# A change to a kernel

A Trainium2 kernel in Tile. Each change is traced through the code before it is run; then its result is given, and at the end why.

## The inputs

From the reference program:

~~~python
D_MODEL = 1024
BATCH = 1
SEQ = 1024
DEPTH = 1
MEM_LEN = 256
CHUNK = 128
SG_GROUPS = 8
SG_GROUP_DIM = 64
SG_WIDTH = SG_GROUPS * SG_GROUP_DIM
MLA_HEADS = 8
MLA_NOPE = 64
MLA_ROPE = 32
MLA_V = 64
MLA_QK = MLA_NOPE + MLA_ROPE
MLA_Q_RANK = 384
MLA_KV_RANK = 256
MLA_WIDTH = MLA_HEADS * MLA_V
MEM_HEADS = 4
MEM_HEAD_DIM = 128
MEM_WIDTH = MEM_HEADS * MEM_HEAD_DIM
N_BRANCH = 3
D_FF = 2816
ROPE_BASE = 10000.0
EPS = 1e-6
Q_BLOCK = 128
NEG = -1e30
COL_U = 0
COL_V = COL_U + SG_WIDTH
COL_CQ = COL_V + SG_WIDTH
COL_CKV = COL_CQ + MLA_Q_RANK
COL_KR = COL_CKV + MLA_KV_RANK
COL_QM = COL_KR + MLA_ROPE
COL_GATE = COL_QM + MEM_WIDTH
IN_COLS = COL_GATE + N_BRANCH * D_MODEL
kernel_name = "hybrid_gated_sgu_mla_memxattn_macaron"
_drawn_inputs = setup_inputs
def setup_inputs(seed: int = 0) -> dict:
    key = jax.random.key(seed)
    ks = iter(jax.random.split(key, 40))
    def nrm(shape, scale):
        return jax.random.normal(next(ks), shape, jnp.float32) * scale
    def gain(n):
        return 1.0 + nrm((DEPTH, n), 0.05)
    L = DEPTH
    d = D_MODEL
    x = nrm((BATCH, SEQ, d), 1.0)
    mem = nrm((BATCH, MEM_LEN, d), 1.0)
    offset = jax.random.randint(next(ks), (BATCH, 1), 0, 1024, dtype=jnp.int32)
    positions = offset + jnp.arange(SEQ, dtype=jnp.int32)[None, :]
    return {
        "x": x,
        "mem": mem,
        "positions": positions,
        "ffn1_norm": gain(d),
        "ffn1_w_gu": nrm((L, d, 2 * D_FF), d ** -0.5),
        "ffn1_w_down": nrm((L, D_FF, d), D_FF ** -0.5),
        "mix_norm": gain(d),
        "w_in": nrm((L, d, IN_COLS), d ** -0.5),
        "b_gate": nrm((L, N_BRANCH * d), 0.02),
        "sg_ln_g": gain(SG_WIDTH),
        "sg_ln_b": nrm((L, SG_WIDTH), 0.02),
        "sg_w": nrm((L, SG_GROUPS, CHUNK, CHUNK), 0.5 * CHUNK ** -0.5),
        "sg_b": 1.0 + nrm((L, SG_GROUPS, CHUNK), 0.1),
        "mla_cq_norm": gain(MLA_Q_RANK),
        "mla_w_uq": nrm((L, MLA_Q_RANK, MLA_HEADS * MLA_QK), MLA_Q_RANK ** -0.5),
        "mla_ckv_norm": gain(MLA_KV_RANK),
        "mla_w_ukv": nrm((L, MLA_KV_RANK, MLA_HEADS * (MLA_NOPE + MLA_V)), MLA_KV_RANK ** -0.5),
        "mla_q_norm": gain(MLA_QK),
        "mla_k_norm": gain(MLA_QK),
        "mem_norm": gain(d),
        "mem_w_kv": nrm((L, d, 2 * MEM_WIDTH), d ** -0.5),
        "mem_q_norm": gain(MEM_HEAD_DIM),
        "mem_k_norm": gain(MEM_HEAD_DIM),
        "w_branch_a": nrm((L, SG_WIDTH, d), SG_WIDTH ** -0.5),
        "w_branch_b": nrm((L, MLA_WIDTH, d), MLA_WIDTH ** -0.5),
        "w_branch_c": nrm((L, MEM_WIDTH, d), MEM_WIDTH ** -0.5),
        "w_out": nrm((L, d, d), d ** -0.5),
        "ffn2_norm": gain(d),
        "ffn2_w_gu": nrm((L, d, 2 * D_FF), d ** -0.5),
        "ffn2_w_down": nrm((L, D_FF, d), D_FF ** -0.5),
    }
def setup_inputs(seed=0):
    import zlib
    import numpy as np
    out = dict(_drawn_inputs(seed))
    spreads = {}
    factors = {'ffn1_norm': 2.752,
     'b_gate': 8.0,
     'sg_ln_g': 53.845,
     'sg_ln_b': 200.0,
     'mla_cq_norm': 8.0,
     'mla_ckv_norm': 8.0,
     'mla_q_norm': 8.0,
     'mla_k_norm': 8.0,
     'mem_norm': 8.0,
     'mem_q_norm': 8.0,
     'mem_k_norm': 8.0,
     'ffn2_norm': 3.354,
     'sg_b': 8.0}
    for name, (base, spread) in spreads.items():
        noise = np.random.default_rng([zlib.crc32(name.encode()), seed]).standard_normal(out[name].shape)
        drawn = base * np.exp(spread * noise) if base else spread * noise
        out[name] = __import__('jax').numpy.asarray(drawn.astype(out[name].dtype))
    for name, factor in factors.items():
        out[name] = (out[name] * factor).astype(out[name].dtype)
    return out
~~~

## The kernel

This version passes the check below. Parts that the changes do not touch are left out, as marked.

~~~python
from contextlib import ExitStack, nullcontext
import concourse.bass as bass
import concourse.tile as tile
from concourse import mybir
from concourse._compat import with_exitstack
from concourse.masks import make_identity
F32 = mybir.dt.float32
F32R = mybir.dt.float32r
BF16 = mybir.dt.bfloat16
I32 = mybir.dt.int32
ACT = mybir.ActivationFunctionType
ALU = mybir.AluOpType
AXX = mybir.AxisListType.X
P = 128
D = 1024
S = 1024
DT = D // P
NT = S // P
F = 2816
FT = F // P
SGW = 512
SGG = 8
H = 8
NOPE = 64
ROPE = 32
QK = NOPE + ROPE
VD = 64
QR = 384
KVR = 256
MH = 4
MD = 128
ML = 256
# ... lines 33 to 40 left out
RW = (LW + SGW) // 2
RSQRT = 1573622528.0
class Kernel:
    def __init__(self, ctx, tc, a, out):
        self.tc, self.nc, self.a, self.out, self.last, self.hold, self.queue = tc, tc.nc, a, out, None, None, None
# ... lines 46 to 50 left out
        self.wp = pool("wp")
        self.tp = pool("tp")
        self.ps = pool("ps", 1, space=bass.MemoryType.PSUM)
        self.dram = pool("dram", 1, space=bass.MemoryType.DRAM)
    def h4(self, dt=F32):
        return self.hp.tile([P, 2, 512], dt, name="h4", tag="h", bufs=16)
    def hrows(self):
        t = [[self.h4(F32R) for _ in range(2)] for _ in range(DT // 2)]
        return [tuple(x[:, d % 2] for x in t[d // 2]) for d in range(DT)]
    def x4(self, dt=F32):
        return self.xp.tile([P, 2, 512], dt, name="x4", tag="x", bufs=10)
    def split_pair(self, room=None):
        return tuple((room or self.x4)(F32R).rearrange("p a w -> p (a w)") for _ in range(2))
    def raw(self):
        return self.wp.tile([P, D], F32, name="raw", tag="raw", bufs=3)
    def wide(self, tag):
        return self.wp.tile([P, D], F32R, name=tag, tag=tag, bufs=5)
    def row(self):
        return self.tp.tile([P, 512], F32, name="t", tag="t", bufs=6)
    def fetch(self, src, rooms=()):
        n, width = src.shape[1:]
        per, rooms = D // width, list(rooms)
        for k0 in range(0, n, per):
            m = min(per, n - k0)
            raw = rooms.pop(0)().rearrange("p a w -> p (a w)") if rooms else self.raw()
            raw = raw[:, :m * width]
            i = self.nc.sync.dma_start(raw, src[:, k0:k0 + m, :].rearrange("p k w -> p (k w)"))
            if self.queue is not None:
                self.after(i, self.queue)
            yield m, width, raw
    def load(self, src, tiles=None, **kw):
        return self.convert(self.fetch(src), tiles, **kw)
    def convert(self, fetched, tiles=None, pool=()):
        out, at = [], 0
        for m, width, raw in fetched:
            hi, lo = tiles() if tiles else (self.wide("whi"), self.wide("wlo"))
# ... lines 87 to 92 left out
    def parts(self, n):
        return [slice(i * 512 // n, (i + 1) * 512 // n) for i in range(n)]
# ... lines 95 to 98 left out
    def banks(self, name):
        return self.tc.tile_pool(name=name, bufs=1, space=bass.MemoryType.PSUM)
    def bank(self):
        return self.ps.tile([P, 512], F32, name="bank", tag="b", bufs=4)
    def split(self, hi, lo, src, eng=None):
        i = self.nc.scalar.copy(hi, src)
        if self.hold is not None:
            self.after(i, self.hold)
        return (eng or self.nc.vector).tensor_tensor(lo, src, hi.bitcast(F32), op=ALU.subtract)
# ... lines 108 to 115 left out
    def mm3(self, out, s, m, first, last, **kw):
        mmul = self.nc.tensor.matmul
        i = mmul(out, s[0], m[0], start=first, stop=False, **kw)
        mmul(out, s[0], m[1], start=False, stop=False, **kw)
        self.last = mmul(out, s[1], m[0], start=False, stop=last, **kw)
        return i
# ... lines 122 to 175 left out
        for _ in range(9):
# ... lines 177 to 186 left out
    def late_constants(self):
        nc, a, const = self.nc, self.a, self.const
        def load(name, shape):
            t = const.tile(shape, F32, name="c_" + name)
            nc.sync.dma_start(t, a[name])
            return t
# ... lines 193 to 215 left out
    def rope_tables(self, rope_g, pos_i, inv):
        nc, a, const, tc = self.nc, self.a, self.const, self.tc
        half = ROPE // 2
# ... lines 219 to 226 left out
        room = [self.row().rearrange("p (k t f) -> p k t f", k=4, t=NT) for _ in range(2)]
# ... lines 228 to 249 left out
        for key, unit in (("h", 2**22), ("m", 2**11), ("i", 1)):
            c = Fraction(unit) / (2 * pi)
            c -= round(c)
            hi = Fraction(round(c * 2**12), 2**12)
# ... lines 254 to 285 left out
    def rotate(self, eng, dst, src, tabs, shape, behind=None):
        half = ROPE // 2
# ... lines 288 to 293 left out
        rows, n = [self.row() for _ in range(2)], shape[-2] * shape[-1] * (shape[1] if nd == 4 else 1)
        dims = "p (t h f) -> p t h f" if nd == 4 else "p (t f) -> p t f"
        r = [rows[i // 2][:, i % 2 * n:(i % 2 + 1) * n].rearrange(dims, f=half, t=shape[1]) for i in range(4)]
        for y, x, c in zip(r, (x1, x2, x2, x1), (c1, s2, c2, s1)):
# ... lines 298 to 300 left out
        eng.tensor_tensor(o1, r[0], r[1], op=ALU.subtract)
        eng.tensor_tensor(o2, r[2], r[3], op=ALU.add)
    def norm_feed(self, acc, x, w, eng=None, late=False):
        sq = self.row()[:, :w]
        i = self.nc.scalar.activation(sq, x, ACT.Square)
        if late:
            self.after(i, self.last)
        if acc is None:
            return sq
        (eng or self.nc.vector).tensor_tensor(acc, acc, sq, op=ALU.add)
        return acc
    def token_sums(self, acc, late=False, bank=None, more=()):
        n = acc.shape[-1] // P
        b = (bank or self.bank)()[:, :n]
        for t in range(n):
            for m, x in enumerate((acc, *more)):
                i = self.nc.tensor.matmul(
                    b[:, t:t + 1], x[:, t * P:(t + 1) * P], self.ones, start=m == 0, stop=m == len(more))
                if late and t == m == 0:
# ... lines 320 to 331 stand in the diff
                    self.after(i, self.last)
            nc.vector.tensor_reduce(
                out[:, t0 * parts:(t0 + m) * parts],
                b[:, :m * P].rearrange("p (x d) -> p x d", d=P // parts), axis=AXX, op=ALU.add)
        self.final = i
        return out
    def norm_scale(self, r, late=False, bank=None):
        n = r.shape[-1]
        b = (bank or self.bank)()
        for t in range(n):
            i = self.nc.tensor.transpose(
                b[:, t * P:(t + 1) * P], r[:, t:t + 1].to_broadcast([P, P]), self.ident)
            if late and t == 0:
                self.after(i, self.last)
        self.final = i
        return b[:, :n * P]
    def after(self, i, first):
        self.tc.add_manual_dep(
            i.ins, first.ins.name,
            mybir.DependencyInfo(mybir.DependencyClass.NoSync, mybir.DependencyReason.DATA),
            reason="order on the engine")
    def norm_put(self, hi, lo, x, g, scale):
# ... lines 354 to 366 left out
    def qkv(self, lat, asides, p1):
        nc, a, tc = self.nc, self.a, self.tc
        half = ROPE // 2
# ... lines 370 to 373 left out
        with tc.tile_pool(name="qkvp", bufs=1) as p:
# ... lines 375 to 431 left out
    def branches(self, br, yt, sink):
# ... lines 433 to 435 left out
        def weights(d):
            if d not in w:
                self.queue = self.sig_mark
                x = self.load(a["w_branch"][br, d // 2])
                self.queue = None
                w[d // 2 * 2], w[d // 2 * 2 + 1] = x[:4], x[4:]
        weights(0)
        yield
        for n, (dt, hf) in enumerate(steps):
            for d, _ in steps[n:n + 2]:
                weights(d)
            sig = self.row()
# ... lines 448 to 452 left out
    def branch_pairs(self, br, yt, more, room, steps, sink):
        nc, a, w, t = self.nc, self.a, {}, {}
        for dt, hf in steps:
            if dt not in w:
                x = self.load(a["w_branch"][br, dt // 2])
                w[dt], w[dt + 1] = x[:4], x[4:]
            if dt not in t:
                t[dt] = [x() for x in ((self.x4, room) if room else (self.x4,) if dt % 2 == 0 else ())]
                for x, src in zip(t[dt], (self.sig[br * DT + dt], more[dt])):
                    nc.sync.dma_start(x, src)
            x = [x[:, hf] for x in t[dt]]
            for src in (self.sig[br * DT + dt], more[dt])[len(x):]:
                x.append(self.row())
                nc.sync.dma_start(x[-1], src[:, hf])
            sig, m = x
            b = self.bank()
            self.branch(b, w[dt], yt, hf)
            nc.vector.tensor_tensor(sig, sig, b, op=ALU.mult)
            nc.gpsimd.tensor_tensor(sig, sig, m, op=ALU.add)
            sink(dt, hf, t[dt][0] if room else sig)
            yield
    def branch(self, ps, wb, yt, hf):
        for j in range(4):
            self.mm3(ps, wb[j], tuple(x[:, hf * 512:hf * 512 + 512] for x in yt[j]), j == 0, j == 3)
# ... lines 477 to 495 left out
            def split(hf):
                vs[hf] = v8("v_hi", hf), v8("v_lo", hf)
                for i, v in enumerate(rows[hf]):
                    self.v_mark = self.split(*(x[:, 2 * i:2 * i + 2] for x in vs[hf]), v)
# ... lines 500 to 562 left out
        ts = [self.wide(n).bitcast(F32) for n in ("whi", "wlo")]
        for t, src in zip(ts, srcs):
# ... lines 565 to 569 left out
        nc.gpsimd.tensor_tensor(ts[0], ts[0], ts[1], op=ALU.add)
        yield ts[0]
    def rounded(self, src, dst, scaled=None):
        nc = self.nc
        hi, lo = self.wide("whi"), self.wide("wlo")
        n = src.shape[1] * src.shape[2]
        hi, lo = hi[:, :n], lo[:, :n]
# ... lines 577 to 585 left out
    def parts_of(self, src, width, room=None):
        n = src.shape[-1]
        ts = [t[:, :n] for t in (room() if room else (self.wide("whi"), self.wide("wlo")))]
# ... lines 589 to 593 left out
        jobs = [self.rounded(self.a["mem_w_kv"][g][:, 2 * c:2 * c + 2], self.wkv[g, c])
                for g in range(2) for c in range(4)]
# ... lines 596 to 607 left out
        when = {}
        for first, some in ((0, jobs), (1, small)):
# ... lines 610 to 629 left out
        v, row = self.nc.vector, self.row()
# ... lines 631 to 635 left out
        half = lambda o: slice(o * P // 2, (o + 1) * P // 2)
# ... lines 637 to 654 left out
        ts = [[self.h4(F32R) for _ in range(2)] for _ in range(2)]
        for t, src in zip(ts, self.mrows):
# ... lines 657 to 661 left out
        def product(w):
            ps = self.mm()
            for d in range(DT):
                for i in range(2):
                    s = tuple(x[d][:, i * P:(i + 1) * P] for x in mt)
                    self.mm3(ps[:, i], s, w[d], d == 0, d == DT - 1)
            return ps
        ps = product(w + self.mem_weights(0, [None], 3))
# ... lines 670 to 675 left out
        ps = product(w)
# ... lines 677 to 688 left out
        for c, room in enumerate(rooms):
# ... lines 690 to 698 left out
        for ts, src in zip(qs, self.mq):
# ... lines 700 to 764 left out
        for _ in filler:
# ... lines 766 to 772 left out
    def attention(self, products):
        nc, tc = self.nc, self.tc
        for _ in range(11):
# ... lines 776 to 788 left out
        with tc.tile_pool(name="att", bufs=1) as p:
# ... lines 790 to 835 left out
            def turn(h, j):
                prs, out = st[h, j], []
                for c in range(j + 1):
                    if c % 2 == 0:
                        hi, lo = (self.wide(n).rearrange("p (c q) -> p c q", c=2) for n in ("whi", "wlo"))
                    b = self.bank()
                    order = (2 * c + 1, 2 * c)
                    for s, kk in enumerate(order):
                        for t in range(2):
                            if kk <= 2 * j + t:
                                at = (2 * s + t) * P
# ... lines 847 to 855 left out
            def value(h, j):
# ... lines 857 to 870 left out
                if h % 2 and j % 2:
# ... lines 872 to 884 left out
                    cols = slice((j - 1) * 2 * P, (j + 1) * 2 * P)
# ... lines 886 to 908 left out
    def mixer(self, lat):
# ... lines 910 to 914 left out
        md, mc = dt([DT, P, 2, 512], "md"), dt([DT, P, 2, 512], "mc")
        def asides():
            lat.turn(1)
            self.mem_t = self.mem_rows()
            yield
            pair = lambda: self.split_pair(self.h4)
            self.mem_w = self.mem_weights(0, [pair] * 3)
            yield
        def sink_a(d, f, sig, ps):
            nc.vector.tensor_tensor(sig, sig, ps, op=ALU.mult)
            nc.sync.dma_start(md[d][:, f], sig)
        def sink_c(d, f, rows):
            if f:
                nc.sync.dma_start(mc[d], rows)
        with tc.tile_pool(name="pv", bufs=1) as self.pv:
            half = ROPE // 2
            for hf in range(2):
                t = slice(hf * 4, hf * 4 + 4)
                self.rotate(
                    nc.gpsimd, lat.krr[:, t], lat.kr[:, t], [x[:, t] for x in self.rope["k"]], [P, NT // 2, half])
            with tc.tile_pool(name="q1", bufs=1) as p1:
                last = self.qkv(lat, asides(), p1)
                with tc.tile_pool(name="sgu", bufs=1) as p:
                    yc = self.sgu(lat.v, p, sink_a, last)
# ... lines 939 to 970 stand in the diff
                self.out[c - n + 1:c + 1, :, cols].rearrange("c p t -> p c t"),
                rows.t[half, c // 2][:, c % 2 - n + 1:c % 2 + 1])
    def run(self):
        nc, tc, a = self.nc, self.tc, self.a
        x1d, x2d = (self.dram.tile([2, DT // 2, P, 2, 512], F32, name=n) for n in ("x1d", "x2d"))
        def from_input(rows, half, p):
            cols = slice(half * 512, half * 512 + 512)
            nc.sync.dma_start(
                rows.take(half, p), a["x"][2 * p:2 * p + 2, :, cols].rearrange("c p t -> p c t"))
        def keep(dst, rows, half, c):
            if c % 2:
                nc.sync.dma_start(dst[half, c // 2], rows.t[half, c // 2])
        with tc.tile_pool(name="f1", bufs=1) as fp, self.banks("f1ps") as self.pm:
            self.constants()
            g_ffn1 = self.const.tile([P, DT], F32, name="g_ffn1")
            norm = OpNorm(self, Rows(self), lambda: g_ffn1, True)
            ffn = SwiGLU(self, a["ffn1_w_gu"], a["ffn1_w_down"], fp, norm, 1)
            ffn.start(
                lambda half, p: from_input(norm.t, half, p),
                lambda: nc.scalar.dma_start(g_ffn1, a["ffn1_norm"]))
            ffn.up(4, self.weight_jobs())
            late = self.late_constants()
# ... lines 993 to 995 left out
            gates = Gates(self, a["w_gate"], fp, norm)
            def sink(half, c):
                add = norm.square(half, c, 2 if (half, c) == (1, DT - 1) else 1)
                keep(x1d, rows, half, c)
                return add
            def root():
                norm.root(0)
            def turn():
                norm.turn(0)
                scale = self.row()
                nc.scalar.copy(scale, norm.s[0])
                norm.s[0] = scale
            do = lambda f, *x: lambda: f(*x)
            sums = []
            def step(n):
                if not sums:
                    sums.append(gates.sum_steps(1))
                for _ in range(n):
                    next(sums[0], None)
            E = mybir.EngineType
            with tc.manual_schedule(engines={E.PE, E.SP, E.DVE, E.Activation}):
# ... lines 1017 to 1045 stand in the diff
                    (0, 1), (), ([(0, "a")], [(1, "a")]),
                    [lambda: None, lambda: ffn.fetch(2, [self.x4] * 2)],
                    turn=5, third=(2, None, [lambda: ffn.spill(0, ffn.w4, nc.vector)]), count=2)
            ffn.up(3)
            rows = Rows(self)
            with tc.manual_schedule(engines={E.PE, E.SP, E.DVE, E.Activation}):
                ffn.down(
                    rows, lambda half, p: nc.sync.dma_start(rows.take(half, p), x2d[half, p]),
                    lambda half, c: self.store(rows, half, c))
class Rows:
    def __init__(self, k):
        self.k, self.t = k, {}
    def take(self, half, p):
        self.t[half, p] = t = self.k.x4()
        return t
    def __call__(self, half, c):
        return self.t[half, c // 2][:, c % 2]
class OpNorm:
# ... lines 1064 to 1070 stand in the diff
        k, acc = self.k, self.acc
        sq, x = k.row(), self.x(half, c)
        for n in k.parts(parts):
            k.nc.scalar.activation(sq[:, n], x[:, n], ACT.Square)
        def add():
            if half in acc:
                for n in k.parts(parts):
                    k.nc.vector.tensor_tensor(acc[half][:, n], acc[half][:, n], sq[:, n], op=ALU.add)
            else:
                acc[half] = sq
        def keep():
            self.more.append(sq)
        add.keep = keep
        return add
    def tokens(self, half):
# ... lines 1086 to 1092 stand in the diff
        self.r[half] = self.k.rms(self.s[half], 4, D)
    def sums(self, half):
        self.tokens(half)
# ... lines 1096 to 1102 stand in the diff
            v.tensor_tensor(t, t, s.unsqueeze(1).to_broadcast([P, 2, 512]), op=ALU.mult)
            return t
        for k in range(2):
            c = 2 * p + k
            v.scalar_tensor_tensor(
                t[:, k], in0=t[:, k], scalar=self.gain()[:, c:c + 1], in1=s, op0=ALU.mult, op1=ALU.mult)
        return t
    def put(self, name, p, src, room=None):
        self.put_later(name, p, src, room)()
    def put_later(self, name, p, src, room=None):
        k = self.k
        hi, lo = ((room or k.h4)(F32R) for _ in range(2))
        self.op.setdefault(name, {})[p] = (hi, lo)
        return k.split_later(hi, lo, src)
    def first(self):
        return [lambda: self.sums(0), lambda: self.turn(0), lambda: self.part(0), lambda: self.part(1)]
    def high(self, p):
        self.rows[p] = [self.norm(0, 2 + p)]
    def low(self, p):
        b12 = self.norm(0, p)
        self.k.nc.vector.tensor_tensor(b12, self.rows[p][0], b12, op=ALU.subtract)
        self.rows[p].append(b12)
# ... lines 1125 to 1131 left out
    def t2(self, p):
# ... lines 1133 to 1135 left out
    def t1(self, p):
# ... lines 1137 to 1139 left out
    def t4(self, p):
# ... lines 1141 to 1143 left out
class Seven:
    def __init__(self, k, w, pool, norm):
        self.k, self.nc, self.norm, self.w, self.pool = k, k.nc, norm, w, pool
        self.quad, self.made, self.mark, self.extra = {}, {}, None, []
    def w4(self, dt=F32):
        return self.pool.tile([P, 2, 512], dt, name="w4", tag="w4", bufs=11)
    def raw(self):
        return self.k.raw().rearrange("p (a w) -> p a w", a=2)
    def fetch(self, f, rooms=None):
        t = [room() for room in rooms or [self.k.x4] * 4]
        for p in range(2):
            self.nc.sync.dma_start(t[p], self.w[f][:, 2 * p:2 * p + 2])
        self.quad[f] = t
    def sums(self, f, rooms=None, order="3241"):
        for _ in self.sum_steps(f, rooms, order):
# ... lines 1159 to 1164 left out
        of = {"3": (s3, a11, a21, ALU.subtract), "2": (s2, a22, s3, ALU.subtract),
              "4": (s4, a12, s2, ALU.subtract), "1": (s1, a21, a22, ALU.add)}
# ... lines 1167 to 1172 left out
    def weights(self, f, part, room=None):
        d, low = self.weights_later(f, part, room)
        low()
        return d
    def weights_later(self, f, part, room=None):
        k, q = self.k, self.quad[f]
        src, names = {
            "a": (q[0], ("a11", "a12")), "s": (q[2:3], ("s2", "s1")), "t": (q[3:], ("s3", "s4")),
            "l": (q[1][:, :1], ("a22",))}[part]
        src, n = src[0] if part in "st" else src, len(names)
        hi, lo = (room(F32R) if room else k.wide(x).rearrange("p (a w) -> p a w", a=2) for x in ("whi", "wlo"))
        hi, lo = hi[:, :n], lo[:, :n]
        return {x: (hi[:, i], lo[:, i]) for i, x in enumerate(names)}, k.split_later(hi, lo, src)
    def product(self, out, w, name, op, first=True, js=range(4)):
        for j in js:
            m = tuple(x[:, j % 2] for x in self.norm.op[op][j // 2])
            s = tuple(x[:, j * P:(j + 1) * P] for x in w[name])
            self.k.mm3(out, s, m, first and j == 0, j == 3, skip_group_check=True)
    def add(self, out, x, y):
        return self.nc.vector.tensor_tensor(out, x, y, op=ALU.add)
    def unit(self, f):
        for _ in self.unit_steps(f):
            pass
    def unit_steps(self, f, after=False):
# ... lines 1197 to 1205 left out
        p1 = k.row()
# ... lines 1207 to 1238 left out
        k, nc, norm = self.k, self.nc, self.norm
        w, asides = dict(w), list(asides)
        x, y, a, z, p1, v1, low = ({} for _ in range(7))
# ... lines 1242 to 1268 left out
        def put(name, src, room=None):
            for p in range(2):
                norm.put(name, p, src[p], room)
        aside()
        b11 = [norm.norm(1, p) for p in range(2)]
# ... lines 1274 to 1277 left out
        b21 = [norm.norm(1, 2 + p) for p in range(2)]
# ... lines 1279 to 1282 left out
        t2 = [norm.t2(p) for p in range(2)]
# ... lines 1284 to 1293 left out
        t1 = [norm.t1(p) for p in range(2)]
# ... lines 1295 to 1304 left out
        t4 = []
# ... lines 1306 to 1323 left out
        for _ in range(3):
# ... lines 1325 to 1327 left out
        for _ in steps:
# ... lines 1329 to 1345 left out
        for _ in steps:
# ... lines 1347 to 1354 left out
    def first(self, f):
        x4, w4, raw = self.k.x4, self.w4, self.raw
        self.fetch(f, ([raw, raw, raw, x4], [w4, w4, x4, x4])[f])
    def turned(self, f, part, room=None):
        self.w0.setdefault(f, {}).update(self.weights(f, part, room))
    def emit(self, f, i, half, row, ps, into=None):
# ... lines 1361 to 1382 left out
    def parts(self, dst, t, gain):
        k = self.k
        qs = k.wide("whi"), k.wide("wlo")
        k.split_gain(*qs, t.rearrange("p a w -> p (a w)"), gain)
        for x, q in zip(qs, dst):
            self.nc.sync.dma_start(q, x.bitcast(F32))
    def run(self):
        k, norm, x4, w4 = self.k, self.norm, self.k.x4, self.w4
        units = [3, 4, ZQ // 2, 5, 6, ZQ // 2 + 1, 7, 8, ZC // 2, *range(9, ZQ // 2), ZU // 2, ZU // 2 + 1]
        rows, pairs, got = k.mem_squares(), [k.query_squares(self.z, p) for p in range(2)], []
        mem, cq = k.row_jobs(), k.latent_squares(self.z)
        jobs = {0: [rows], 1: [rows], 4: [mem[0]], 5: [mem[0], pairs[0]], 6: [pairs[0]], 7: [mem[1]],
                8: [mem[1], pairs[1]], 9: [pairs[1]], 10: [cq], 11: [cq]}
        sums = {2: k.mem_root, 7: lambda t: k.query_roots(0, t), 10: lambda t: k.query_roots(1, t), 12: k.latent_sums}
        E = mybir.EngineType
        with k.tc.manual_schedule(engines={E.PE}):
# ... lines 1399 to 1417 left out
        for n, room in zip(ns, rooms):
# ... lines 1419 to 1422 left out
        k, nc, norm, rw = self.k, self.nc, self.norm, self.rw
        A11, A21, A22, A12, S2 = range(0, 10, 2)
        tt, act = nc.vector.tensor_tensor, nc.scalar.activation
# ... lines 1426 to 1435 left out
        def product(out, w, name, first=False, ps=range(2)):
            for p in ps:
                for t in range(4):
                    for i in range(2):
                        s = tuple(x[:, i, t * P:(t + 1) * P] for x in norm.op[name][p])
                        k.mm3(out[t][:, :RW], s, w[2 * p + i], first and p + i == 0, p + i == 2, skip_group_check=True)
        def room(take, w=RW):
            ts = [take() for _ in range(2)]
            return [ts[t // 2][:, t % 2, :w] for t in range(4)], ts
# ... lines 1445 to 1447 left out
        h4, w4, lat = k.h4, self.w4, Latents(k, self.cq)
# ... lines 1449 to 1456 left out
        p1, high = room(h4)
# ... lines 1458 to 1467 left out
        v1, _ = room(w4)
# ... lines 1469 to 1508 left out
        self.k, self.src, self.v, self.xs, self.scaled = k, src, {}, {}, {}
# ... lines 1510 to 1521 left out
        at = slice(half * 4, half * 4 + 4)
# ... lines 1523 to 1537 left out
    def load(self):
        k = self.k
        self.cq = [k.split_pair() for _ in range(2)]
        for ts, src in zip(self.cq, self.src):
            for t, x in zip(ts, src):
                k.nc.sync.dma_start(t.bitcast(F32), x)
    def turn(self, half, bank=None):
# ... lines 1545 to 1548 left out
        cols = slice(half * 512, half * 512 + 512)
# ... lines 1550 to 1553 left out
class SwiGLU(Seven):
    KT = FT // 2
# ... lines 1556 to 1568 left out
    def emit(self, f, i, half, row, ps, into=None):
# ... lines 1570 to 1583 left out
    def start(self, load_x, load_g):
        k, nc, norm, E = self.k, self.nc, self.norm, mybir.EngineType
        v = nc.vector
        bank = {0: [k.bank() for _ in range(2)], 1: [k.single() for _ in range(2)]}
        scale, gate, gains, adds = [], [], [], []
        def feed(half, c):
            add = norm.square(half, c)
            x, g = norm.x(half, c), norm.gain()[:, c:c + 1]
            if half == 0 and c < 5:
                v.tensor_scalar(x, x, g, None, op0=ALU.mult)
                add()
            elif half == 0:
                add()
                gains.append(lambda: nc.scalar.activation(x, x, ACT.Copy, scale=g))
                if c != 6:
                    for gain in gains:
                        gain()
                    gains.clear()
            else:
                adds.append(add if c < 6 else add.keep)
                nc.scalar.activation(x, x, ACT.Copy, scale=g)
# ... lines 1605 to 1607 left out
        def rows(half, cs, group=1):
# ... lines 1609 to 1615 left out
        def first(n):
            for t, i in zip(self.quad[0], (n, 1 - n)):
                at = 2 * (t is self.quad[0][1]) + i
                nc.sync.dma_start(t[:, i], self.w[0][:, at])
        def keep(half):
            if not scale:
                scale.append(k.x4())
            nc.scalar.copy(scale[0][:, 1 - half], norm.s[half])
# ... lines 1624 to 1638 left out
        with k.tc.manual_schedule(engines={E.PE, E.DVE, E.Activation, E.SP}):
# ... lines 1640 to 1670 left out
            b22, t3 = norm.rows.pop(0)
# ... lines 1672 to 1693 left out
            self.units(
                (1, 2), {**w, 2: {}}, ((), [(2, "t")]),
                [lambda: next(steps, None), lambda: (keep(1), self.fetch(3, [k.x4] * 2))], 4, (3, None, [amid]), 0)
            self.spill(0, self.w4, v)
            self.spill(1, None, v)
    def spill(self, j, room=None, eng=None):
        nc = self.nc
        h1, h2 = self.hid.pop(2 * j), self.hid.pop(2 * j + 1)
        ta, tb = (room or self.raw)(), self.w4()
        b11, b12, b21, b22 = h1[:, 0], h1[:, 1], h2[:, 0], h2[:, 1]
        sub = lambda d, x, y: (eng or nc.gpsimd).tensor_tensor(d, x, y, op=ALU.subtract)
        t1, t2, t3, t4 = ta[:, 0], ta[:, 1], tb[:, 0], tb[:, 1]
        sub(t1, b12, b11)
        sub(t2, b22, t1)
        sub(t3, b22, b12)
        sub(t4, b21, t2)
        for n, t in (("b11", b11), ("b21", b21), ("b22", b22), ("t3", t3), ("t1", t1), ("t2", t2), ("t4", t4)):
            nc.sync.dma_start(self.td[n][:, j], t)
    def up(self, first, jobs={}):
        with self.k.tc.manual_schedule(engines={mybir.EngineType.PE}):
            for f in range(first, FT):
                if f not in self.quad:
                    self.fetch(f)
                self.extra += jobs.get(f - first, [])
# ... lines 1718 to 1724 stand in the diff
        steps = [range(j, min(j + 2, KT)) for j in range(0, KT, 2)]
        last = len(steps) - 1
        tt = nc.vector.tensor_tensor
        sub = lambda q, d, a, b: tt(q[d], q[a], q[b], op=ALU.subtract)
        loops = [
            (A11, "b11", (A11, A21), lambda q: sub(q, A11, A11, A21)),
            (A11, "t3", (A22,), lambda q: tt(q[A21], q[A21], q[A22], op=ALU.add)),
            (A21, "t1", (A12,), lambda q: sub(q, A11, A22, A11)),
            (A11, "t2", (), lambda q: sub(q, A11, A12, A11)),
            (A11, "b22", (), None),
            (A12, "b21", (), None),
            (A22, "t4", (), None)]
        order = [(n, s) for n in range(len(loops)) for s in range(len(steps))]
        todo, ready, split, acts, late = list(order), {}, {}, {}, []
        for n in range(len(loops)):
            for s in range(len(steps)):
                acts[n, s] = []
        def fetch(n, s):
            js = steps[s]
            for i in loops[n][2]:
                for j in js:
                    if len(quad[j]) == i:
                        t = (k.h4 if i < 2 or j < 5 else self.w4)()
                        quad[j] += [t[:, 0], t[:, 1]]
                    f, h = 2 * j + i // 2, (0, 1, 1, 0)[i]
                    nc.sync.dma_start(quad[j][i], self.w_down[f][:, h * 512:h * 512 + 512])
            t = self.w4()[:, :len(js)]
            nc.sync.dma_start(t, self.td[loops[n][1]][:, js[0]:js[0] + len(js)])
            ready[n, s] = t
# ... lines 1754 to 1770 left out
        def loop(n):
            then = loops[n][3]
            banks, held = [(k.single if n % 2 else k.bank)() for _ in range(4)], []
            for s, js in enumerate(steps):
# ... lines 1775 to 1777 left out
                if loads and n in (1, 2):
                    load(*loads.pop(0))
                if (n, s) in pre:
                    flush()
                for f in pre.get((n, s), ()):
                    f()
                held += split.pop((n, s))
                if (n, s) != order[-2]:
                    for c in range(4):
                        cols = slice(c * P, c * P + P)
                        for j, wh, wl, th, tl in held:
                            k.mm3(banks[c], (wh[:, cols], wl[:, cols]), (th, tl), j == 0, j == KT - 1)
# ... lines 1790 to 1792 left out
                        then(quad[j])
                if (n, s) == order[-3]:
                    prepare(n, s + 1)
                    prepare(n, s + 2)
                elif s < last - 1:
                    prepare(n, s + 1)
# ... lines 1799 to 1805 stand in the diff
            return banks
        def acc(c, half, b, parts=1):
            y = x(half, c)
            for n in k.parts(parts):
                nc.vector.scalar_tensor_tensor(y[:, n], in0=b[:, n], scalar=0.5, in1=y[:, n], op0=ALU.mult, op1=ALU.add)
        def plan(n, per, *fs):
            fs = [lambda c=c, f=f: f(c) for c in range(4) for f in fs]
            for i, f in enumerate(fs):
                acts[n, next(s for s in range(len(steps)) if i < sum(per[:s + 1]))].append(f)
        def first(b):
            def f(c):
                if not r:
                    t = [self.w4() for _ in range(2)]
                    r.extend(t[i // 2][:, i % 2] for i in range(4))
                nc.scalar.activation(r[c], b[c], ACT.Copy, scale=0.5)
            return f
# ... lines 1822 to 1825 left out
        def more(half, c0):
# ... lines 1827 to 1840 left out
        for _ in range(3):
# ... lines 1842 to 1863 left out
def layout(inputs):
# ... lines 1865 to 1871 left out
    def cols(w, width):
        k, n = w.shape
        return c(w.reshape(k // P, P, n // width, width).transpose(2, 1, 0, 3))
# ... lines 1875 to 1881 left out
    w = i["w_in"].reshape(D, -1)
    at = 0
    w_u, at = w[:, at:at + SGW], at + SGW
    w_v, at = w[:, at:at + SGW], at + SGW
    w_cq, at = w[:, at:at + QR], at + QR
    x = np.concatenate([w[:, at:at + KVR + ROPE], w_cq[:, 2 * P:], w_v], 1)
    x = x.reshape(2, 2, 2, P, 2, RW).transpose(4, 0, 1, 3, 2, 5).reshape(2, 2, 2, P, 2 * RW)
    r["w_rows"], at = c(np.stack([x[0, 0], x[1, 0], x[1, 1], x[0, 1]])), at + KVR + ROPE
    w_qm, at = w[:, at:at + MH * MD], at + MH * MD
    w = np.concatenate([w[:, at:], w_qm, w_u, w_cq[:, :2 * P]], 1).reshape(2, 4, P, ZB // 2, 2, P).transpose(3, 2, 4, 0, 1, 5)
    w = np.stack([w[:, :, 0, 0], w[:, :, 0, 1], w[:, :, 1, 1], w[:, :, 1, 0]], 2)
    r["w_gate"] = c(w.reshape(ZB // 2, P, 4, 512))
    r["b_gate"] = c(i["b_gate"].reshape(3 * DT, P).T)
    for n in ("sg_ln_g", "sg_ln_b", "mla_ckv_norm", "mla_q_norm", "mla_k_norm"):
        r[n] = i[n].reshape(-1)
    r["sg_w"] = c(i["sg_w"].reshape(SGG, P, P).transpose(2, 0, 1))
    r["sg_b"] = c(i["sg_b"].reshape(SGG, P).T)
    w = cols(i["mla_w_uq"].reshape(QR, H * QK), H * QK // 2)
    r["mla_w_uq"] = c(w.transpose(1, 0, 2, 3).reshape(P, 2 * QR // P, H * QK // 2))
    r["mla_w_ukv"] = cols(i["mla_w_ukv"].reshape(KVR, H * (NOPE + VD)), H * (NOPE + VD) // 2)
    r["mem_w_kv"] = cols(i["mem_w_kv"].reshape(D, 2 * MH * MD), MH * MD)
    for n in ("mem_q_norm", "mem_k_norm"):
# ... lines 1904 to 1910 stand in the diff
    import concourse.bacc as _bacc
    import concourse.tile as _tile
    from concourse import mybir as _mybir
    from concourse.bass_utils import run_bass_kernel_spmd as _run
    nc = _bacc.Bacc("TRN2", target_bir_lowering=False, num_devices=1, dynamic_dma_scratch_size=1024)
    arrays, aps = {}, {}
# ... lines 1917 to 1921 left out
    out = nc.dram_tensor("out_0_dram", (DT, P, S), F32, kind="ExternalOutput").ap()
# ... lines 1923 to 1925 left out
    return np.ascontiguousarray(r.results[0]["out_0_dram"].reshape(D, S).T).reshape(1, S, D)
~~~

## The check

Each version is built for the chip and then run in the instruction-level simulator with its race detector on. The run must end, and the outputs must be finite and agree with the reference within bounds. A version can fail by a data race, a semaphore race, a deadlock, NaN or inf, wrong values, a read of memory that it has not written, or a refusal by the build. The simulator fills memory that was never written with NaN and refuses most reads of bytes that still belong to an earlier tile. Tile gives a tile its slot at its first write; tiles of one tag take their slots in the order in which the code first writes them, while other ready work may be reordered; a deadlock over slots is found when the kernel is built.

## Change 1, to the kernel above

~~~diff
--- before.py
+++ after.py
@@ -320,12 +320,12 @@
                     self.after(i, self.last)
         self.final = i
         return b
-    def turned_sums(self, acc, parts=1, late=False):
+    def turned_sums(self, acc, parts=1, late=False, bank=None):
         nc, n = self.nc, acc.shape[-1] // P
         out = self.stat("ts", NT * 2)[:, :n * parts]
         for t0 in range(0, n, 4):
             m = min(4, n - t0)
-            b = self.bank()
+            b = (bank or self.bank)()
             for t in range(m):
                 i = nc.tensor.transpose(b[:, t * P:(t + 1) * P], acc[:, (t0 + t) * P:(t0 + t + 1) * P], self.ident)
                 if late and t0 == t == 0:
@@ -939,32 +939,154 @@
         each = [(d, f) for d in range(DT) for f in range(2)]
         first = [(d, f) for f in range(2) for d in range(4)]
         yb = self.attention(self.branch_pairs(2, yc, md, self.x4, first + each[8:], sink_c))
-        merged = [self.hrows() for _ in range(2)]
-        for _ in self.branch_pairs(
-                1, yb, mc, None, each, lambda d, f, x: self.split(*merged[f][d], x)):
-            pass
-        return merged
-    def project(self, merged, norm, sink):
-        nc, a = self.nc, self.a
-        tasks = []
-        for half in range(2):
-            for c in range(DT):
-                w = self.load(a["w_out"][c])
-                b = self.bank()
-                for k in range(DT):
-                    self.mm3(b, w[k], merged[half][k], k == 0, k == DT - 1)
-                x, parts = norm.x(half, c), 2 if (half, c) == (1, DT - 1) else 1
-                for n in self.parts(parts):
-                    nc.vector.tensor_tensor(x[:, n], x[:, n], b[:, n], op=ALU.add)
-                norm.feed(half, c, parts)
-                sink(half, c)
-                if tasks:
-                    tasks.pop(0)()
-            tasks = norm.first() if half == 0 else tasks
-        for t in tasks:
-            t()
+        return yb, mc
+    def out_jobs(self):
+        self.wo = self.dram.tile([7, 2, 2, P, D], F32, name="wo")
+        A11, A12, A22, A21 = range(4)
+        parts = ((A11,), (A11, A21, A22), (A21, A22), (A11, A21, A22, A12), (A11, A21), (A12,), (A22,))
+        def job(n, g):
+            x = self.raw()
+            src = self.a["w_out"][g]
+            self.nc.sync.dma_start(x, src[parts[n][0]])
+            for i in parts[n][1:]:
+                self.nc.gpsimd.dma_start(x, src[i], accum_op=ALU.add)
+            yield
+            hi = self.wide("whi")
+            lo = x.bitcast(F32R)
+            self.split(hi, lo, x)
+            for d, t in zip(self.wo[n, g], (hi, lo)):
+                self.nc.sync.dma_start(d, t.bitcast(F32))
+            yield
+        jobs = [job(n, g) for n in range(7) for g in range(2)]
+        when = {}
+        for i, j in enumerate(jobs):
+            q = 4 + i * 5 // 3
+            for at, k in ((q, 1), (q + 4, 0)):
+                at = when.setdefault((at // 6, at % 6), [])
+                at.insert(0 if k == 0 else len(at), lambda j=j: next(j))
+        return when
+    def merge(self, yb, mc, room, norm, load, sink):
+        nc, tt, h4 = self.nc, self.nc.vector.tensor_tensor, self.h4
+        names = ("b11", "b12", "b22", "b21")
+        raw = {n: [room() for _ in range(2)] for n in names}
+        w, op, x, banks = {}, {}, norm.x, {}
+        def put(name, p, src):
+            hi, lo = h4(F32R), h4(F32R)
+            op.setdefault(name, {})[p] = (hi, lo)
+            self.split(hi, lo, src)
+        def branch(name, k):
+            top, col = name[1] == "2", name[2] == "2"
+            dt, hf = 4 * top + k, int(col)
+            if dt not in w:
+                y = self.load(self.a["w_branch"][1, dt // 2])
+                w[dt], w[dt + 1] = y[:4], y[4:]
+            if k % 2 == 0:
+                branch.sig = self.x4()
+                for i in range(2):
+                    nc.sync.dma_start(branch.sig[:, i], self.sig[DT + dt + i][:, hf])
+            sig, m = branch.sig[:, k % 2], self.row()
+            nc.sync.dma_start(m, mc[dt][:, hf])
+            b = self.bank()
+            self.branch(b, w[dt], yb, hf)
+            tt(sig, sig, b, op=ALU.mult)
+            nc.gpsimd.tensor_tensor(raw[name][k // 2][:, k % 2], sig, m, op=ALU.add)
+        def weights(n):
+            out = []
+            for g in range(2):
+                ts = self.wide("whi"), self.wide("wlo")
+                for t, src in zip(ts, self.wo[n, g]):
+                    nc.sync.dma_start(t.bitcast(F32), src)
+                out += [tuple(t[:, u * 512:u * 512 + 512] for t in ts) for u in range(2)]
+            return out
+        def product(key, take, ws, name, first, last=True):
+            if first:
+                banks[key] = [None] * 4
+            for u in range(4):
+                if first:
+                    banks[key][u] = take()
+                for k in range(4):
+                    m = tuple(t[:, k % 2] for t in op[name][k // 2])
+                    s = tuple(t[:, k * P:(k + 1) * P] for t in ws[u])
+                    self.mm3(banks[key][u], s, m, first and k == 0, k == 3, skip_group_check=True)
+                yield u, banks[key][u]
+        def add(half, c, b, sign=ALU.add, parts=1):
+            y = x(half, c)
+            for n in self.parts(parts):
+                tt(y[:, n], y[:, n], b[:, n], op=sign)
+        for k in range(4):
+            branch("b11", k)
+            if k % 2:
+                put("b11", k // 2, raw["b11"][k // 2])
+        for k in range(4):
+            branch("b12", k)
+        ws = weights(0)
+        for k in range(4):
+            branch("b22", k)
+            if k % 2:
+                p = k // 2
+                b11, b12, b22 = (raw[n][p] for n in ("b11", "b12", "b22"))
+                tt(b12, b12, b22, op=ALU.subtract)
+                tt(b11, b12, b11, op=ALU.subtract)
+                put("t2", p, b11)
+        for k in range(4):
+            branch("b21", k)
+        load()
+        p1 = []
+        w2 = weights(1)
+        for u, b in product("a", self.single, ws, "b11", True):
+            p1.append(self.row())
+            nc.scalar.copy(p1[u], b)
+        for p in range(2):
+            b11, b22 = raw["b11"][p], raw["b22"][p]
+            put("b22", p, b22)
+            nc.vector.scalar_tensor_tensor(b22, in0=b22, scalar=-1.0, in1=b11, op0=ALU.mult, op1=ALU.subtract)
+        for p in range(2):
+            put("t1", p, raw["b22"][p])
+        ws = weights(2)
+        for u, b in product("x", self.bank, w2, "t2", True):
+            add(1, 2 * u + 1, b, ALU.subtract)
+        for u in range(4):
+            nc.gpsimd.tensor_tensor(x(0, 2 * u), x(0, 2 * u), p1[u], op=ALU.add)
+        for p in range(2):
+            put("t3", p, raw["b12"][p])
+        w2 = weights(3)
+        for u, b in product("x", None, ws, "t1", False):
+            add(0, 2 * u + 1, b, ALU.subtract)
+        for u in range(4):
+            nc.gpsimd.tensor_tensor(x(0, 2 * u + 1), x(0, 2 * u + 1), p1[u], op=ALU.subtract)
+        for p in range(2):
+            put("b21", p, raw["b21"][p])
+            tt(raw["b21"][p], raw["b21"][p], raw["b11"][p], op=ALU.add)
+        ws = weights(4)
+        for u, b in product("x", None, w2, "b22", False):
+            add(0, 2 * u, b)
+            norm.feed(0, 2 * u)
+        for u in range(4):
+            nc.gpsimd.tensor_tensor(x(1, 2 * u + 1), x(1, 2 * u + 1), p1[u], op=ALU.subtract)
+        for p in range(2):
+            put("t4", p, raw["b21"][p])
+        w2 = weights(5)
+        for u, b in product("y", self.bank, ws, "t3", True):
+            add(0, 2 * u + 1, b)
+            norm.feed(0, 2 * u + 1)
+            sink(0, 2 * u + 1)
+        ws = weights(6)
+        tasks, norm.take = [None, *norm.first()], self.single
+        for u, b in product("a", None, w2, "b21", False):
+            add(1, 2 * u, b)
+            norm.feed(1, 2 * u)
+            if u:
+                tasks[u]()
+        for u, b in product("y", None, ws, "t4", False):
+            parts = 2 if u == 3 else 1
+            if u == 0:
+                tasks[4]()
+                norm.take = None
+            add(1, 2 * u + 1, b, parts=parts)
+            norm.feed(1, 2 * u + 1, parts)
+            sink(1, 2 * u + 1)
     def store(self, rows, half, c):
-        cols = slice(half * 512, half * 512 + 512)
+        cols = slice(512 - half * 512, 1024 - half * 512)
         n = 1 if half == 1 and c >= DT - 2 else 2
         if n == 1 or c % 2:
             self.nc.sync.dma_start(
@@ -1017,29 +1139,34 @@
                 ffn.down(
                     rows, lambda half, p: from_input(rows, half, p), sink,
                     {(5, 2): [do(norm.tokens, 0), root], (5, 3): [turn]},
-                    {(1, 0): [do(gates.first, 0)], (1, 4): [do(gates.sums, 0)],
+                    {(5, 0): [do(gates.first, 0)], (5, 2): [do(gates.sums, 0)],
                      (5, 3): [do(norm.high, 0), do(norm.low, 0)], (5, 4): [do(norm.apart, 0), do(gates.first, 1)],
                      (5, 5): [do(norm.high, 1)], (6, 0): [do(norm.low, 1)], (6, 1): [do(norm.apart, 1)],
                      (6, 2): [do(gates.turned, 0, "t", self.h4)], (6, 3): [do(step, 1)],
                      (6, 4): [do(gates.turned, 0, "a"), do(step, 3)]},
-                    late)
+                    late, self.out_jobs())
                 gates.units(
                     (0, 1), {0: gates.w0[0], 1: {}}, ([(1, "t")], [(1, "a")]),
                     [lambda: None, do(gates.fetch, 2, [self.x4, gates.w4])], turn=5, third=(2, [self.x4, gates.w4], ()))
             latents = gates.run()
             self.sig, self.z, self.mq = gates.z, gates.z, gates.q
         with self.banks("mixps") as self.pm:
-            merged = self.mixer(latents)
+            yb, mc = self.mixer(latents)
         with tc.tile_pool(name="f2", bufs=1) as fp, self.banks("f2ps") as self.pm:
             rows = Rows(self)
-            for half in range(2):
-                for p in range(DT // 2):
-                    nc.sync.dma_start(rows.take(half, p), x1d[half, p])
             norm = OpNorm(self, rows, lambda: self.g_ffn2)
             ffn = SwiGLU(self, a["ffn2_w_gu"], a["ffn2_w_down"], fp, norm, 2)
-            for f in range(2):
-                ffn.fetch(f, [ffn.w4] * 4)
-            self.project(merged, norm, lambda half, c: keep(x2d, norm.t, half, c))
+            def load():
+                for half, p in ((1, 0), (1, 1), (1, 2), (1, 3), (0, 0), (0, 1), (0, 2), (0, 3)):
+                    nc.sync.dma_start(rows.take(half, p), x1d[1 - half, p])
+            def sink(half, c):
+                if (half, c) == (0, 1):
+                    ffn.fetch(0, [ffn.w4] * 4)
+                elif (half, c) == (0, 3):
+                    ffn.fetch(1, [ffn.w4] * 4)
+                keep(x2d, norm.t, half, c)
+            with tc.manual_schedule(engines={mybir.EngineType.PE}):
+                self.merge(yb, mc, ffn.w4, norm, load, sink)
             E = mybir.EngineType
             with tc.manual_schedule(engines={E.PE, E.DVE, E.Activation}):
                 ffn.units(
@@ -1064,7 +1191,7 @@
     def __init__(self, k, rows, gain, scaled=False):
         self.k, self.x, self.t, self.gain, self.scaled = k, rows, rows, gain, scaled
         self.acc, self.r, self.s, self.op, self.rows = {}, {}, {}, {}, {}
-        self.more = []
+        self.more, self.take = [], None
     def feed(self, half, c, parts=1):
         self.square(half, c, parts)()
     def square(self, half, c, parts=1):
@@ -1086,7 +1213,7 @@
         k = self.k
         more, self.more = self.more, []
         if half == 0 and not self.scaled:
-            self.s[half] = k.turned_sums(self.acc.pop(half), late=True)
+            self.s[half] = k.turned_sums(self.acc.pop(half), late=True, bank=self.take)
         else:
             self.s[half] = k.token_sums(self.acc.pop(half), late=k.last is not None, more=more)
     def root(self, half):
@@ -1096,7 +1223,7 @@
         self.root(half)
     def turn(self, half):
         k = self.k
-        self.s[half] = k.norm_scale(self.r[half], late=k.last is not None)
+        self.s[half] = k.norm_scale(self.r[half], late=k.last is not None, bank=self.take)
     def norm(self, half, p):
         t, s, v = self.t.t[half, p], self.s[half], self.k.nc.vector
         if self.scaled:
@@ -1718,7 +1845,7 @@
                 self.unit(f)
                 if f % 2 and f < FT - 1:
                     self.spill(f // 2)
-    def down(self, rows, load, sink, pre={}, post={}, aside=iter(())):
+    def down(self, rows, load, sink, pre={}, post={}, aside=iter(()), jobs={}):
         k, nc, KT = self.k, self.nc, self.KT
         A11, A21, A22, A12 = range(4)
         quad, r, x = [[] for _ in range(KT)], [], rows
@@ -1799,7 +1926,7 @@
                 if s == last - 1 and n + 1 < len(loops):
                     prepare(n, last)
                     prepare(n + 1, 0)
-                for act in [*acts[n, s], *post.get((n, s), ())]:
+                for act in [*acts[n, s], *post.get((n, s), ()), *jobs.get((n, s), ())]:
                     act()
                 if n > 0:
                     next(aside, None)
@@ -1904,7 +2031,9 @@
         r[n] = i[n].reshape(MD, 1)
     w = np.stack([cols(i["w_branch_" + n].reshape(-1, D), P) for n in "abc"])
     r["w_branch"] = c(w.reshape(3, DT // 2, 2, P, 4, P).transpose(0, 1, 3, 2, 4, 5)).reshape(3, DT // 2, P, 8, P)
-    r["w_out"] = cols(i["w_out"].reshape(D, D), P)
+    w = i["w_out"].reshape(2, 4, P, 2, 2, 2, P).transpose(3, 5, 0, 2, 4, 1, 6)
+    w = np.stack([w[:, 0, 0], w[:, 0, 1], w[:, 1, 1], w[:, 1, 0]], 1)
+    r["w_out"] = c(w.reshape(2, 4, P, D))
     return r
 def kernel(**inputs):
     import numpy as np
~~~

### Trace

1. The hunks in order.
- `turned_sums` gets `bank=`, which picks its PSUM tile.
- `mixer` returns `yb, mc`; `merged` and `project` go.
- `out_jobs` is new: DRAM `wo` [7,2,2,P,D], tags `raw` and `whi`, DMAs from SP and accumulating DMAs from GpSimd.
- `merge` is new: tags `w4`, `h`, `x`, `t`, `raw`, `whi`/`wlo`, PSUM from `bank` and `single`.
- `store` swaps the column halves.
- `run`: `gates.first(0)` and `gates.sums` move to loop 5, jobs are passed to `down`, rows load from `x1d[1 - half]`, and PE is scheduled manually.
- `OpNorm` gets `take`; `down` runs `jobs`; `w_out` is laid out in quadrants.

2. Layout. `reshape(2, 4, P, 2, 2, 2, P).transpose(3, 5, 0, 2, 4, 1, 6)` gives [c0, c2, R, P, c1, k, P], with column tile 4·c0+2·c1+c2. The stack order (c2,R) = 00, 01, 11, 10 matches `A11, A12, A22, A21 = range(4)`. So i selects even or odd output tiles, and u = 2·c0+c1 gives c = 2u+i, as in `x(half, 2 * u + 1)`. `reshape(2, 4, P, D)` leaves u in 512-column blocks with k·128 inside, which is what `t[:, u * 512:u * 512 + 512]` and `t[:, k * P:(k + 1) * P]` read.

3. Are the signs right when every weight part is a plain sum? Let T1=B12−B11, T2=B22−T1, T3=B22−B12, T4=T2−B21. The code forms `b12` = B12−B22 = −T3, `b11` = b12−B11 = −T2, `b22` = −B22+T2 = −T1 and `b21` = B21−T2 = −T4. Negating A11 and A12 in the seven-product scheme needs:
- C11 = a + A12·B21
- C12 = a − n1T2 − n2T1 + n3B22
- C21 = −a + n1T2 − n4T3 − n6T4
- C22 = −a + n1T2 + n2T1 − n4T3

Bank `x` holds −n1T2, subtracted into `x(1, odd)`; then −n1T2−n2T1, subtracted into `x(0, odd)`; then with n3B22, added into `x(0, even)`. Bank `y` holds −n4T3, added into `x(0, odd)`, then −n4T3−n6T4 into `x(1, odd)`. Bank `a` with n5 goes to `x(1, even)`. `p1` is added to `x(0, even)` and subtracted from both odd sets. All four agree if norm half 0 is token half 1.

4. That holds: `rows.take(half, p), x1d[1 - half, p]`. `keep(x2d, ...)` and the last `down` use the swapped half, and `cols = slice(512 - half * 512, 1024 - half * 512)` turns it back.

5. Accumulation. `first and k == 0` starts each bank once; later products go on without start in the same full 512-column bank. The ACT copy to `p1` and the DVE adds read between groups, and the Trainium skill's PSUM page allows a synchronised read of a partial sum. Tile orders accesses to the same tile, so PE waits for those reads.

6. `h` slots (16). b11 4, t2 8, b22 12, t1 16. t3 is put after the products of b11 and t2: 8+4. b21 is put after t1's product: b22, t3, b21 = 12. t4 follows b22's product: 12. When `part(0)` runs, b21 and t4 hold 8; the old code held `merged[1]`, also 8. Could `yb` sit in this tag? The old code had 16 `merged` tiles live while `yb` was still read, so it cannot.

7. `t` slots (6). In the n3 loop `p1` holds 4, because its last read follows the loop. `feed(0, 0)` leaves its row as `acc`: 5. Each later `sq` makes 6 and is freed by the add. Exactly full, with no cycle.

8. `w4` (11): eight raw operands. The first `ffn.fetch` comes at `(0, 1)`, after `put("t4", ...)`, so the eight are past their last reads. `x` (10): `branch.sig` takes one tile per two branches, while `load()` of eight rows stands after the last branch that reads `yb`. The lines that place `yb` are left out; the old pass ran with one x4 per dt pair, the same demand. `wide` (5): at most two weight sets of two tiles each.

9. PSUM. `bank` serves the branches, then four for `x`, then four for `y`, each after the previous last read. `single` serves `a`. At n5 u=1, `sums(0)` takes a `single`: a[0] was freed by `add(1, 0)`. At u=2 `turn(0)` takes another, freed after the norms. `norm.take = None` precedes any half-1 turn. tasks[1..3] and tasks[4] run all four of `norm.first()`. No wait points forward in PE order.

10. `out_jobs` timing. q = 4+i·5//3: 4, 5, 7, 9, 10, 12, ..., 25, with ends at q+4: 8, 9, 11, ..., 29. Six steps per loop (11 pairs by two), so the last end is (4,5). At step 7 jobs 0, 1, 2 are live: three raws. At 9 job 1 ends before job 3 starts, since `insert(0, ...)` puts ends first. The maximum is 3, equal to `bufs=3`. `gates.first(0)`, with three raws, now sits at (5,0), after all jobs. The aside steps left for `down` are those of `rope_tables`, which takes its room from `self.row()`, so they need none.

11. The job's `hi` tile in `down`: at s=last−1, program order has three prepared `whi` live plus one, under 5. Its SP stores follow its split, so the manual SP and ACT orders agree.

12. Accumulating DMA. `self.nc.gpsimd.dma_start(x, src[i], accum_op=ALU.add)` is issued from GpSimd, which the skill's DMA page requires for accumulation. That page warns that a write landing inside an accumulate is lost unless the earlier completion is awaited. All these DMAs name the same tile `x`, so Tile places a wait between each. Rows are 1024 elements.

13. In-place split: `lo = x.bitcast(F32R)`. ACT reads `x` into `hi`; DVE then writes x−hi over `x` with identical patterns, ordered through `hi` and `x`. `wo` is a tracked DRAM tile, fully written for all (n, g) before `weights(n)` reads it.

14. Legality. GpSimd operands in `merge` (`sig`, `m`, `p1`, rows) are SBUF; each DVE op has one PSUM input. `zip(self.wo[n, g], (hi, lo))` iterates a DRAM view; how it ends is not printed, a small build risk.

15. Moved gates work: `first(0)` (5,0), `sums` (5,2); `first(1)` (5,4) and `turned` (6,2) stand where they were. Writers stay before readers; its x4 is freed at (6,2), before `step` writes the next one.

16. Nothing above fails. The riskiest new access is the repeated accumulate into one `raw` tile, closed by Tile's waits on `x`; the tightest counts are `t` at 6 of 6 and `raw` at 3 of 3. The forecast is a pass.

Verdict before the run: it passes the check (chance of passing: 77 in 100).

### Result

The version passed the check. It also gave the right result on a Trainium2 chip.

## Why change 1 passed

A near version deadlocked:

~~~text
DeadlockException: Deadlock detected!
Tile bank_13468 (needed by I-13469, InstMatmult from kernel.py::330) is waiting for a slot of tag 'b' of pool 'ps' (bufs=4); all of that tag's slots are held by bank_13360, bank_13384, bank_13408, bank_13426.
Tile whi_13652 (needed by I-13654, InstTensorCopy from kernel.py::109) is waiting for a slot of tag 'whi' (without tag= or offset=, a tile's tag is its name) of pool 'wp' (bufs=5); all of that tag's slots are held by whi_13352, whi_13356, whi_13444, whi_13448, whi_13644.
If the tiles on a line above must be live at the same time, raise bufs= for their tag or give some of them another tag.
[cut]
~~~

From that version to this one (the hunks that bear on the fault; one other is left out):

~~~diff
--- before.py
+++ after.py
@@ -321,10 +321,10 @@
         self.final = i
         return b
-    def turned_sums(self, acc, parts=1, late=False):
+    def turned_sums(self, acc, parts=1, late=False, bank=None):
         nc, n = self.nc, acc.shape[-1] // P
         out = self.stat("ts", NT * 2)[:, :n * parts]
         for t0 in range(0, n, 4):
             m = min(4, n - t0)
-            b = self.bank()
+            b = (bank or self.bank)()
             for t in range(m):
                 i = nc.tensor.transpose(b[:, t * P:(t + 1) * P], acc[:, (t0 + t) * P:(t0 + t + 1) * P], self.ident)
@@ -1074,11 +1072,15 @@
             sink(0, 2 * u + 1)
         ws = weights(6)
-        tasks = norm.first()
+        tasks, norm.take = [None, *norm.first()], self.single
         for u, b in product("a", None, w2, "b21", False):
             add(1, 2 * u, b)
             norm.feed(1, 2 * u)
-            tasks.pop(0)()
+            if u:
+                tasks[u]()
         for u, b in product("y", None, ws, "t4", False):
             parts = 2 if u == 3 else 1
+            if u == 0:
+                tasks[4]()
+                norm.take = None
             add(1, 2 * u + 1, b, parts=parts)
             norm.feed(1, 2 * u + 1, parts)
@@ -1190,5 +1192,5 @@
         self.k, self.x, self.t, self.gain, self.scaled = k, rows, rows, gain, scaled
         self.acc, self.r, self.s, self.op, self.rows = {}, {}, {}, {}, {}
-        self.more = []
+        self.more, self.take = [], None
     def feed(self, half, c, parts=1):
         self.square(half, c, parts)()
@@ -1212,5 +1214,5 @@
         more, self.more = self.more, []
         if half == 0 and not self.scaled:
-            self.s[half] = k.turned_sums(self.acc.pop(half), late=True)
+            self.s[half] = k.turned_sums(self.acc.pop(half), late=True, bank=self.take)
         else:
             self.s[half] = k.token_sums(self.acc.pop(half), late=k.last is not None, more=more)
@@ -1222,5 +1224,5 @@
     def turn(self, half):
         k = self.k
-        self.s[half] = k.norm_scale(self.r[half], late=k.last is not None)
+        self.s[half] = k.norm_scale(self.r[half], late=k.last is not None, bank=self.take)
     def norm(self, half, p):
         t, s, v = self.t.t[half, p], self.s[half], self.k.nc.vector
~~~

The easiest place to break is the norm transposes inside the "a" loop. By then `product("y", self.bank, ws, "t3", True)` holds all four `b` slots. Each is released only after `add(1, 2 * u + 1, b, parts=parts)` in the later "t4" loop.

The near version drew `b = self.bank()` in `turned_sums`. Its message shows `bank_13468`, needed by an `InstMatmult`, waiting for tag `b` with `bufs=4` while four banks hold it; these are likely the four "y" banks. PE runs under `manual_schedule`, so the "t4" matmuls stand behind that transpose, and their adds would free the slots: a cycle. The `whi` line is likely downstream.

Here `norm.take = self.single`, passed as `bank=self.take` by `tokens` and `turn`, moves both transposes to the other tag. In the "a" loop `add(1, 2 * u, b)` is the last read of each `single` bank, and `if u:` starts `sums(0)` only after a[0] and a[1] have been added. No later PE instruction is needed to free a slot. `norm.take = None` comes after `tasks[4]()`, when half 0's transposes have been issued. The rule comes from the message and from the build's slot check on the printed order.

The trace in hindsight. The forecast was right. Step 9 decided it: "a[0] was freed by `add(1, 0)`" closes the real hazard, though it does not say that `bank` would have deadlocked there.

Step 14 is false in "each DVE op has one PSUM input": `tt(b12, b12, b22, op=ALU.subtract)` has none; at most one is true. Step 16 is false in "the tightest counts are `t` at 6 of 6 and `raw` at 3 of 3": step 6's `h` is at 16 of 16 and step 9's `b` at 4 of 4. It also named the accumulate as the riskiest access, not the transposes.

Step 11's "three prepared `whi`" and step 15's freeing of `x4` rest on left-out lines. The pass settles that the `zip` in step 14 builds.

To carry over. When a step that allocates a PSUM tile is moved into a loop on a manually ordered PE, check which tag it draws from and whether that tag's holders are released only by PE work behind it.
